# A change to a kernel

A Trainium2 kernel in raw Bass. Each change is traced through the code before it is run; then its result is given, and at the end why.

## The inputs

From the reference program:

~~~python
D_MODEL = 2048
BATCH = 1
SEQ = 256
DEPTH = 1
HEAD_DIM = 128
ATTN_WIDTH = 3 * D_MODEL // 4
N_ATTN_HEADS = ATTN_WIDTH // HEAD_DIM
ATTN_GROUPS = ((128, 1), (512, 4), (2048, 16))
N_GROUPS = len(ATTN_GROUPS)
HEADS_PER_GROUP = N_ATTN_HEADS // N_GROUPS
ATTN_OUT_WIDTH = HEADS_PER_GROUP * HEAD_DIM
BAND = 128
ROPE_THETA = 10000.0
POOL_WIDTH = D_MODEL // 4
POOL_WINDOWS = (2, 4, 8, 16)
POOL_GROUP = POOL_WIDTH // len(POOL_WINDOWS)
IN_WIDTH = 3 * ATTN_WIDTH + POOL_WIDTH + 2 * D_MODEL
PEER_HEADS = 8
PEER_QUERY_DIM = 256
PEER_HALF = PEER_QUERY_DIM // 2
PEER_N_KEYS = 128
PEER_N_EXPERTS = PEER_N_KEYS * PEER_N_KEYS
PEER_TOPK = 16
PEER_CHUNK = 128
EPS = 1e-6
CTX_LEN = 256
GRID_W = 64
DA_HEADS = 8
DA_HALF = HEAD_DIM // 2
MLA_HEADS = 8
MLA_NOPE = 128
MLA_ROPE = 64
MLA_V = 128
Q_RANK = 384
KV_RANK = 256
ROPE_DIM = 64
ROPE_BASE = 10000.0
D_FF = 5632
CONV_W = 3
N_MOD = 6
Q_BLOCK = 128
DA_WIDTH = DA_HEADS * HEAD_DIM
MLA_WIDTH = MLA_HEADS * MLA_V
def setup_inputs(seed=0):
    out = dict(first_inputs(seed))
    for name, value in second_inputs(seed + 1).items():
        if name != "x":
            out[name + "_2"] = value
    return out
def setup_inputs(seed=0):
    import zlib
    import numpy as np
    out = dict(_drawn_inputs(seed))
    spreads = {}
    factors = {'ada_b': 3.513,
     'norm1_g': 8.0,
     'pool_scale': 3.372,
     'norm2_g': 6.858,
     'final_g': 2.877,
     'norm1_w_2': 7.817,
     'q_norm_w_2': 8.0,
     'kv_norm_w_2': 8.0,
     'w_uq_2': 3.122,
     'lambda_q1_2': 4.538,
     'lambda_q2_2': 8.0,
     'lambda_k2_2': 8.0,
     'subln_w_2': 17.28,
     'norm2_w_2': 3.768,
     'conv_b_2': 8.0}
    for name, (base, spread) in spreads.items():
        noise = np.random.default_rng([zlib.crc32(name.encode()), seed]).standard_normal(out[name].shape)
        drawn = base * np.exp(spread * noise) if base else spread * noise
        out[name] = jnp.asarray(drawn.astype(out[name].dtype))
    for name, factor in factors.items():
        out[name] = (out[name] * factor).astype(out[name].dtype)
    return out
~~~

## The kernel

This version passes the check below. Parts that the changes do not touch are left out, as marked.

~~~python
from contextlib import ExitStack
import numpy as np
import concourse.bass as bass
from concourse import mybir
ALU = mybir.AluOpType
ACT = mybir.ActivationFunctionType
AX = mybir.AxisListType.X
F32 = mybir.dt.float32
F32R = mybir.dt.float32r
U32 = mybir.dt.uint32
P = 128
T = 256
D = 2048
KC = D // P
EPS = 1e-6
# ... lines 16 to 31 left out
CTX = 256
TA = CTX + T
H2 = 8
# ... lines 35 to 38 left out
RING = 4
BANKS = 4
U = 8
PIECES = 4
APART = 64 / 1024
DEEP = 2 * PIECES
PB = 4
OHT, OHB = 4, 4
TWO = 2
# ... lines 48 to 60 stand in the diff
MIX_AFTER = 35
SPLIT, USED = {}, {}
# ... lines 63 to 69 stand in the diff
    _t += _tiles * _pieces
    _n += _tiles * _pieces - _outs
CONST = {}
_t = 0
for _name, _n in (("mask0", 3 * P), ("mask1", 3 * T), ("cos1", T), ("sin1", T), ("perm1", P),
                  ("ident", P), ("cos2", T), ("sin2", T), ("perm2", P), ("iota", P), ("rcount", 4 * T), ("ones", P)):
# ... lines 76 to 87 left out
NORMS = (("a1", KC, T, D, True), ("kv", 2, TA, 2 * P, False), ("q", 3, T, 3 * P, False))
NORM_AT = {n[0]: i for i, n in enumerate(NORMS)}
RUN = {"b1": 0, "a2": 1, "ctx": 2, "b2": 3, "f2": 4}
# ... lines 91 to 93 left out
def before(name, what):
    ahead = NORMS[:NORM_AT[name]]
    if what == "squares":
        return sum(max(1, n[1] // 4) for n in ahead)
    if what == "scaled":
        return sum(n[1] for n in ahead)
    return sum(n[1] for n in ahead if n[4])
class Chain:
    def __init__(self, eng, sem):
        self.eng, self.sem, self.n, self.turn = eng, sem, 0, None
# ... lines 104 to 106 left out
    def sync(self):
        if self.turn is None:
            self.eng.wait_ge(self.sem, self.n)
        else:
            base, i, per = self.turn
            self.eng.wait_ge(self.sem, i * per + (base + self.n))
# ... lines 113 to 116 left out
        self.turn = (self.n, i, per)
        self.n = 0
    def leave(self, turns):
        base, _, per = self.turn
        assert self.n == per, (self.n, per)
        self.n, self.turn = base + per * turns, None
def build_program(nc, A, out):
    with ExitStack() as ctx:
# ... lines 125 to 138 left out
        rs = sb("rs", [P, TA])
# ... lines 140 to 142 left out
        cb = sb("cb", [P, 2, D])
# ... lines 144 to 146 left out
        ring_low = nc.alloc_sbuf_tensor_at("ring_low", [P, RING, D], F32R, offset=nc.lookup_mloc("ring").addr)[:]
        def split_room(name, kb, *shape):
            return nc.alloc_sbuf_tensor_at(name, [P, *shape], F32R, offset=arena_at + int(kb * 1024))[:]
        ps = ctx.enter_context(nc.psum_tensor("ps", [P, 8, 512], F32))
        gates_dram = nc.dram_tensor("gates_scratch", (NG, P, NBLK, 16 * BLK), F32, kind="Internal").ap()
        def room(kb, *shape, dt=F32):
            n = int(np.prod(shape))
            at = int(kb * 256)
            assert at + n <= 105 * 256, (kb, shape)
            v = arena[:, at:at + n]
            if dt is not F32:
                v = v.bitcast(dt)
            if len(shape) == 2:
                return v.rearrange("p (a b) -> p a b", a=shape[0])
            if len(shape) == 3:
                return v.rearrange("p (a b c) -> p a b c", a=shape[0], b=shape[1])
            return v
        def cst(name):
            return const[:, CONST[name][0]:CONST[name][1]]
        def vc(name):
            return vec[:, VEC[name][0]:VEC[name][1]]
# ... lines 168 to 217 left out
        X2 = nc.alloc_sbuf_tensor_at("x2", [P, KC, TA], F32, offset=arena_at + 81 * 1024)[:]
        X2L, X2H = split_room("x2_low", 81, KC, TA), split_room("x2_high", 49, KC, TA)
        W2 = split_room("w_parts_2", 113 + APART, DEEP, PB * P)
        q2 = room(0, H2, T)
        k2 = room(8, H2, TA)
        v2 = room(24, 4, H2 * P)
        cq = room(40, 3, T)
# ... lines 225 to 232 stand in the diff
        adaf = ada[:, :, :].rearrange("p a b -> p (a b)")
        prob = [adaf[:, 1024 * j:1024 * j + 1024].rearrange("p (a b) -> p a b", a=2) for j in range(3)]
        wt2 = [adaf[:, 3072 + 512 * j:3584 + 512 * j] for j in range(2)]
        rs8 = room(0, H2, T)
        sq8 = room(8, H2, T)
        ML, MH = split_room("heads_low", 16 + 2 * APART, KC, T), split_room("heads_high", 32 + 2 * APART, KC, T)
        WO2 = split_room("w_parts_out_2", APART, DEEP, PB * P)
        HH, HL = split_room("hidden_high", 32, FF, T), split_room("hidden_low", 92 + 2 * APART, FF, T)
        WF = split_room("w_parts_ff", 76 + APART, DEEP, PB * P)
        gp = [const[:, 264 * j:264 * j + T + 2] for j in range(2)]
        gc = [const[:, 528 + T * j:528 + T * (j + 1)] for j in range(2)]
        def rope_step(n):
            if n < 4:
# ... lines 246 to 256 stand in the diff
                if p == 6:
                    return None, i * (per // 4) + (OUTS["down"] + n)
                return i * (11 * per // 4) + (3 + USED["down"] + 11 * n + (p - 6 if p >= 7 else p - 5)), None
            if j == PIECES - 1:
                return None, i * per + (OUTS[stage_name] + u - 1)
            return i * (3 * per) + (USED[stage_name] + 3 * u + j - 2), None
        w_slot = [sem(f"w_slot{j}") for j in range(RING)]
        acc_full = sem("acc_full")
        acc_free = sem("acc_free")
# ... lines 266 to 280 left out
        squared = sem("squared")
        summed = sem("summed")
        var_ready = sem("var_ready")
        std_ready = sem("std_ready")
        scaled = sem("scaled")
        shifted = sem("shifted")
        rotated = sem("rotated")
        roped = sem("roped")
# ... lines 289 to 305 left out
        final_ready = sem("final_ready")
# ... lines 307 to 341 left out
        def _(sp):
            def load(slot, src, made, n=D):
                if made is not None:
                    sp.wait_ge(acc_full, made)
                sp.dma_start(ring[:, slot % RING, 0:n], src).then_inc(w_slot[slot % RING], 16)
            sp.dma_start(cb[:, 0, :], A["c"]).then_inc(c_in, 16)
            for t in range(32):
                if t >= 8:
                    sp.wait_ge(a0_used, t - 7)
                sp.dma_start(ada0[t % 8], A["ada"][t]).then_inc(a0_slot[t % 8], 16)
                if t == 8:
                    sp.dma_start(hT[:], A["x"]).then_inc(x_in, 16)
                if t == 16:
                    sp.dma_start(cst("ones"), A["const"][:, CONST["ones"][0]:]).then_inc(const_in, 16)
                    sp.dma_start(vec[:], A["vec"]).then_inc(const_in, 16)
            for u in range(RING):
                load(u, A["w_in"][u], None)
            sp.dma_start(const[:, 0:CONST["ones"][0]], A["const"][:, 0:CONST["ones"][0]]).then_inc(tables_in, 16)
            sp.dma_start(mixw, A["pool_mix"]).then_inc(tables_in, 16)
# ... lines 361 to 371 left out
            first = OUTS["peer"] + 1 - RING
            with sp.Fori(0, NG) as i:
                for u in range(32):
                    src = A["peer_down"] if u < 16 else A["peer_up"]
                    load(u, src[i * 16 + u % 16], i * 32 + (first + u))
            first = OUTS["q2"] + 1 - RING
            with sp.Fori(0, 3) as i:
                for u in range(U):
# ... lines 380 to 392 stand in the diff
                    load(u, A["w_up_2"][i * RING + u], i * RING + (first + u))
            for u in range(RING):
                load(u, A["w_down_2"][u], first + 88 + u, 11 * P)
            with sp.Fori(0, KC - 1) as i:
                for u in range(RING):
                    if u < 3:
                        sp.wait_ge(piece_used, i * 11 + (PIECES - 1 + USED["down"] + 3 * u + 3))
                    load(u, A["w_down_2"][i * 4 + (4 + u)], None if u < 3 else i + (OUTS["down"] + 1), 11 * P)
            for b in range(4):
                sp.wait_ge(final_ready, KC + 4 * (b + 1))
# ... lines 403 to 405 left out
        def _(pool_e):
            def ada_load(tile, slot, src):
                pool_e.wait_ge(a_free, tile + 1)
                pool_e.dma_start(ada[:, slot, :], src).then_inc(a_slot[slot], 16)
# ... lines 410 to 413 left out
            pool_e.wait_ge(acc_full, OUTS["wq"])
            pool_e.dma_start(keys, A["keys"]).then_inc(keys_in, 16)
# ... lines 416 to 423 left out
            pool_e.dma_start(cb[:, 0, :], A["c_2"]).then_inc(c2_in, 16)
            pool_e.dma_start(cb[:, 1, :], A["c_ctx_2"]).then_inc(c2_in, 16)
# ... lines 426 to 434 left out
            pool_e.wait_ge(acc_full, OUTS["peer"] + 32 * (NG - 1) + 16)
            pool_e.dma_start(ctxT, A["ctx"]).then_inc(ctx_in, 16)
        @block.scalar
        def _(act):
            ch = Chain(act, act_done)
            def act_fn(*a, **k):
                return nc.scalar.activation(*a, **k)
            def norm(name, src, sqd, dst, shift=None, cols=T, high_to=None, also_high=None):
                i, n = NORM_AT[name], NORMS[NORM_AT[name]][1]
                for b in range(max(1, n // 4)):
                    w = min(4, n)
                    act_fn(sqd[:, 4 * b:4 * b + w, :], src[:, 4 * b:4 * b + w, :], ACT.Square).then_inc(squared, 1)
                act.wait_ge(var_ready, i + 1)
                act_fn(rs[:, 0:cols], rs[:, 0:cols], ACT.Sqrt).then_inc(std_ready, 1)
                if shift is not None:
                    for k in range(n):
                        act.wait_ge(scaled, before(name, "scaled") + k + 1)
                        act_fn(dst[:, k, :] if high_to is None else high_to[:, k, :], dst[:, k, :], ACT.Identity,
                               bias=shift[:, k:k + 1]).then_inc(shifted, 1)
                if also_high is not None:
                    act.wait_ge(shifted, before(name, "shifted") + n)
                    for b in range(4):
                        act_fn(also_high[:, 4 * b:4 * b + 4, :], dst[:, 4 * b:4 * b + 4, :], ACT.Copy)\
                            .then_inc(xh_ready, 1)
# ... lines 459 to 465 left out
            def shift_high(name, z, x, xh, gain, shift, blocks=range(4)):
                at = KC * RUN[name]
# ... lines 468 to 474 left out
            def high(parts, stage_name, i, per, u, slot, n=PIECES * PB, pieces=PIECES, fresh=False):
# ... lines 476 to 517 left out
            for k in range(36):
# ... lines 519 to 522 left out
                else:
                    to = ga[:, k - 4, :] if k < 20 else gb[:, k - 20, :]
# ... lines 525 to 571 left out
            for n in range(16):
# ... lines 573 to 576 left out
                act.wait_ge(acc_full, o + 1)
# ... lines 578 to 581 left out
            for tb in range(2):
                act.wait_ge(cand_ready, tb + 1)
                act_fn(ids[:, 2, :].rearrange("p (h k) -> p h k", h=EH), cv, ACT.Exp).then_inc(gate_exp, 1)
                act.wait_ge(ids_turned, tb + 1)
# ... lines 586 to 598 left out
            act_fn(cb[:, 0, :], cb[:, 0, :], ACT.Silu).then_inc(c_silu, 1)
            act_fn(cb[:, 1, :], cb[:, 1, :], ACT.Silu).then_inc(c_silu, 1)
            act.wait_ge(g_stored[0], 16 + 16 * NBLK // 2)
            act.wait_ge(g_stored[1], 16 + 16 * NBLK // 2)
            def gelu(i, u):
                act.wait_ge(acc_full, i * 32 + (OUTS["peer"] + u + 1))
# ... lines 605 to 609 left out
                        tile_in("peer", i, 32, u + 1)
# ... lines 611 to 619 left out
            def squares_of(c):
                act.wait_ge(acc_free, BANKS + OUTS["peer"] + 32 * (NG - 1) + 16 + c + 1)
# ... lines 622 to 624 left out
                tile_in("peer", 0, 32, u)
# ... lines 626 to 632 left out
            act_fn(rs[:, T:2 * T], rs[:, T:2 * T], ACT.Sqrt).then_inc(root_first, 1)
            shift_high("a2", sq_h, X2[:, :, CTX:], X2H[:, :, CTX:], coef_f, mod2[:, 0:KC])
            act.wait_ge(ctx_in, 16)
            for b in range(4):
                square(sq_ctx[:, 4 * b:4 * b + 4, :], ctxT[:, 4 * b:4 * b + 4, :])
            def out_copy(o, to, n=T):
                act.wait_ge(acc_full, o + 1)
                src = ps[:, o % BANKS, 0:n]
# ... lines 641 to 646 stand in the diff
                if n + 1 < 30:
                    name, u = in2_tile(n + 1)
                    tile_in("in2", 0, 0, n + 1)
                    high(W2, name, 0, 0, u, (n + 1) % RING)
                if n == 2:
                    root("ctx")
# ... lines 653 to 658 stand in the diff
                    out_copy(OUTS[name] + u, q2[:, u, :]).then_inc(acc_free, 1)
                elif name == "k2":
                    out_copy(OUTS[name] + u, k2[:, u, :], TA).then_inc(acc_free, 1)
                elif name == "c2":
                    to = ckv[:, u, :] if u < 2 else kr if u == 2 else cq[:, u - 3, :]
                    out_copy(OUTS[name] + u, to, TA if u < 3 else T).then_inc(acc_free, 1)
                elif u % 2:
                    act.wait_ge(acc_full, OUTS[name] + u + 1)
# ... lines 667 to 680 stand in the diff
                two = u < 16
                act.wait_ge(max_ready, 8 + 1 + u + 1)
                for j in range(2 if two else 1):
                    c = 4 * (u % 3) + j
                    ins = act_fn(prob[u % 3][:, j, :], ps[:, 2 * (u % 3) + j, :], ACT.Exp,
# ... lines 686 to 693 left out
            def stage_out(u):
                head, qb = u // 2, u % 2
                act.wait_ge(o_ready, 8 + u + 1)
                cols, src = slice(qb * P, (qb + 1) * P), ps[:, 7, (u % 2) * P:(u % 2 + 1) * P]
                if u >= 16:
                    act_fn(mix[:, head, cols], src, ACT.Copy).then_inc(mix_raw, 1)
                    act_fn(MH[:, head, cols], src, ACT.Copy).then_inc(o_copied, 1)
                else:
                    act_fn(mix[:, head, cols], src, ACT.Copy).then_inc(o_copied, 1)
            stage_exp(0)
            for s in range(32 + 1):
# ... lines 705 to 710 left out
                if s in (17, 18):
                    four = slice(4 * (s - 17), 4 * (s - 17) + 4)
                    act.wait_ge(o_copied, 8 + 16)
                    act_fn(sq8[:, four, :], mix[:, four, :], ACT.Square).then_inc(sub_sq, 1)
                if s == 23:
                    act.wait_ge(sub_var, 2)
                    act_fn(rs8, rs8, ACT.Sqrt).then_inc(sub_std, 1)
# ... lines 718 to 722 left out
                    tile_in("wo2", 0, 0, 0)
                    high(WO2, "wo2", 0, 0, 0, 0)
            for n in range(1, KC + 3):
                if n < 16:
                    tile_in("wo2", 0, 0, n)
                    high(WO2, "wo2", 0, 0, n, n % RING)
                elif n < 18:
                    tile_in("up", 0, U, n - 16)
# ... lines 731 to 733 left out
                if n >= 3:
                    c = n - 3
                    act.wait_ge(acc_free, BANKS + OUTS["wo2"] + c + 1)
# ... lines 737 to 739 left out
            def gate_row(i, p):
                act.wait_ge(acc_full, i * U + (OUTS["up"] + 2 * p + 1))
# ... lines 742 to 750 left out
                        tile_in("up", i, U, u + 1)
# ... lines 752 to 759 left out
            def down_high(i, u):
                act.wait_ge(w_slot[u % RING], i * (16 * 16 // RING) + 16 * ((TILES["down"] + u) // RING + 1))
# ... lines 762 to 765 left out
            for u in range(16):
                down_high(3, u)
                if u in (2, 4, 6):
                    c = 2 * (u - 2)
                    act.wait_ge(acc_free, BANKS + OUTS["down"] + c + 4)
                    square(X[:, c:c + 4, :], hT[:, c:c + 4, :])
                if u in (9, 13):
                    c = 12 + (u - 9) // 4
                    act.wait_ge(acc_free, BANKS + OUTS["down"] + c + 1)
                    square(X[:, c, :], hT[:, c, :])
            root_table()
            for c in (14, 15):
                act.wait_ge(acc_free, BANKS + OUTS["down"] + c + 1)
                square(X[:, c, :], hT[:, c, :])
            root("f2")
        @block.tensor
        def _(pe):
            mm = nc.tensor.matmul
# ... lines 784 to 794 stand in the diff
                    ins = mm(to, ring[:, slot % RING, (at + k) * P:(at + k + 1) * P], moving(k),
                             start=(k == 0), stop=(k == n - 1))
                return ins
            def one(tile, o, emit):
                pe.wait_ge(w_slot[tile % RING], 16 * (tile // RING + 1))
# ... lines 800 to 807 left out
            def piece(to, parts, m, wait, slot, at, first, n, high, low, k_all):
                pe.wait_ge(lo_ready, wait)
                for b in range(n):
                    k = first + b
                    w_high = parts[:, m, b * P:(b + 1) * P]
                    w_low = ring_low[:, slot, (at + b) * P:(at + b + 1) * P]
                    mm(to, w_high, high(k), start=(k == 0), stop=False)
# ... lines 815 to 825 stand in the diff
                    pe.wait_ge(xl_ready, x_low + j + 1)
                    for t in range(2):
                        if j == 0:
                            bank(OUTS[name] + t)
                        ins = piece(to[t], parts, PIECES * t + j,
                                    i * (per * PIECES) + (16 + SPLIT[name] + PIECES * t + j + 1),
                                    t, PB * j, PB * j, PB, high, low, KC)
                        if j == PIECES - 1:
                            ins.then_inc(acc_full, 1)
# ... lines 835 to 843 left out
            def split_summed(name, parts, high, low, run):
                for u in range(16):
                    bank(OUTS[name] + u)
                    split_tile(name, 0, 0, u, ps[:, (OUTS[name] + u) % BANKS, 0:T], parts,
                               lambda k: high[:, k, :], lambda k: low[:, k, :])
                    if u >= 2:
# ... lines 850 to 856 stand in the diff
                        pe.wait_ge(lo_ready, i * (per * PIECES) + (16 + SPLIT[name] + PIECES * u + j + 1))
                        for tb in range(tbs):
                            to, tok = bank_of(tb), slice(tb * P, (tb + 1) * P)
                            for b in range(2):
# ... lines 861 to 867 stand in the diff
                                ins = mm(to, high[:, k, tok], w_low, start=False, stop=(k == KC - 1),
                                         skip_group_check=True)
                        ins.then_inc(piece_used if j < PIECES - 1 else acc_full, 1)
            pe.wait_ge(const_in, 32)
            norm_sum("a1", X, KC)
# ... lines 873 to 880 left out
            for m in range(HEADS // 2):
# ... lines 882 to 884 left out
                for n in (2 * m, 2 * m + 1):
                    if n >= 2:
                        pe.wait_ge(roped, n - 1)
                    mm(ps[:, 4 + n % 2, :], cst("perm1"), qk[:, 2 * n:2 * n + 2, :], start=True, stop=True)\
                        .then_inc(rotated, 1)
            def s1(u):
                hs, qb = u // 2, u % 2
                if u == 0:
                    pe.wait_ge(roped, 12)
# ... lines 894 to 923 left out
            for k in range(36):
                o = OUTS["gate"] + k + (4 if k > MIX_AFTER else 0)
                one(TILES["gate"] + k, o,
                    lambda s, b: blocks(ps[:, b, 0:T], s, KC, lambda c: X[:, c, :]).then_inc(acc_full, 1))
                if k == MIX_AFTER:
                    pe.wait_ge(pooled, 1)
                    for g in range(4):
                        o = OUTS["gate"] + MIX_AFTER + 1 + g
                        bank(o)
                        mm(ps[:, o % BANKS, 0:T], mixw[:, g, :], pads[2][:, g, PAD:], start=True, stop=True)\
                            .then_inc(acc_full, 1)
# ... lines 935 to 944 left out
            for t in range(8):
                src = attn if t % 2 == 0 else pool
                pe.wait_ge(w_slot[t % RING], 16 * ((TILES["branch"] + t) // RING + 1))
                for n in range(4):
                    o = OUTS["branch"] + 4 * t + n
                    bank(o)
                    blocks(ps[:, o % BANKS, 0:T], t, 4, lambda c: src[:, c, :], at=4 * n).then_inc(acc_full, 1)
# ... lines 952 to 974 left out
            for tb in range(2):
                pe.wait_ge(ids_ready, tb + 1)
                if tb:
                    pe.wait_ge(ids_copied, tb)
# ... lines 979 to 990 left out
            def expert_tile(i, u):
                pe.wait_ge(acc_free, i * 32 + (OUTS["peer"] + u + 1))
                xh, xl = (XH, XL) if u < 16 else (ATH, ATL)
                for j in range(PIECES):
                    if u == 16:
                        pe.wait_ge(at_ready, i * 16 + (PB * (j + 1) + TWO))
# ... lines 997 to 999 left out
                    ins.then_inc(piece_used if j < PIECES - 1 else acc_full, 1)
# ... lines 1001 to 1005 left out
                    expert_tile(i, u)
            for u in range(32):
                expert_tile(NG - 1, u)
                if u >= 18:
# ... lines 1010 to 1020 stand in the diff
                sum_squares("ctx", c, c // 4 + 1, sq_ctx, last=(c == KC - 1))
            for u in range(2, 8):
# ... lines 1023 to 1044 stand in the diff
                for n in range(8):
                    o = OUTS["ukv"] + 8 * t + n
                    bank(o)
                    if t == 0:
                        ins = blocks(ps[:, o % BANKS, :], tile, 2, lambda k: ckv[:, k, :], at=2 * n)
# ... lines 1050 to 1069 stand in the diff
                    pe.wait_ge(roped, 12 + 13)
                if u >= 3:
                    pe.wait_ge(exp_ready, 8 + u - 2)
                cols = slice(qb * P, (qb + 1) * P)
                if u < 16:
# ... lines 1075 to 1121 left out
            def up_tiles(i, first):
                for u in range(first, U):
                    pe.wait_ge(acc_free, i * U + (OUTS["up"] + 2 * (u // 2) + 2))
                    for j in range(PIECES):
# ... lines 1126 to 1128 left out
                        ins.then_inc(piece_used if j < PIECES - 1 else acc_full, 1)
# ... lines 1130 to 1133 left out
            def down_tiles(i, last=False):
                for n in range(4):
                    pe.wait_ge(acc_free, i * 4 + (OUTS["down"] + n + 1))
                    for p in range(12):
# ... lines 1138 to 1142 left out
                        ins.then_inc(piece_used if p < 11 else acc_full, 1)
# ... lines 1144 to 1153 left out
        def _(dve):
            ch = Chain(dve, dve_done)
            vv = nc.vector
            def ada_row(slot, wait, c_row, to):
                dve.wait_ge(a_slot[slot], wait)
                vv.tensor_tensor_reduce(ada[:, slot, :], ada[:, slot, :], c_row, 1.0, 0.0, ALU.mult, ALU.add,
# ... lines 1160 to 1170 stand in the diff
                for k in range(n):
                    vv.scalar_tensor_tensor(dst[:, k, :], src[:, k, :], gain[:, k:k + 1], rs[:, 0:cols],
                                            ALU.mult, ALU.mult).then_inc(scaled, 1)
                dve.wait_ge(scaled, before(name, "scaled") + n)
            def gain_of(scale, g):
                ch.link(vv.scalar_tensor_tensor(coef[:], scale, 1.0, g, ALU.add, ALU.mult))
            def mean(name):
                dve.wait_ge(sum_ready, RUN[name] + 1)
                vv.tensor_scalar(rs[:, 0:T], ps[:, 4, 0:T], 1.0 / D, EPS, ALU.mult, ALU.add).then_inc(mean_ready, 1)
# ... lines 1180 to 1209 left out
            def low(parts, ready, u, slot, n=PIECES * PB, pieces=PIECES):
                for j in range(pieces):
                    w = min(PB, n - PB * j) * P
                    m = (pieces * u + j) % DEEP
                    cols = slice(j * PB * P, j * PB * P + w)
# ... lines 1215 to 1242 left out
            def rope(step, rot_n, bankn, chunk, w, a, b, cos, sin):
                dve.wait_ge(rotated, rot_n + 1)
                ch.tick(vv.tensor_tensor(a, ps[:, bankn, 0:w].rearrange("p (a b) -> p a b", b=T), sin, ALU.mult))
                ch.link(vv.tensor_tensor(b, chunk, cos, ALU.mult))
                vv.tensor_tensor(chunk, a, b, ALU.add).then_inc(roped, 1)
                dve.wait_ge(roped, rot_n + 1)
            def both(name, n):
                return cst(name).unsqueeze(1).broadcast_to([P, n, T])
            dve.wait_ge(tables_in, 32)
            at = 56
# ... lines 1253 to 1267 left out
            def pool_rows():
# ... lines 1269 to 1271 left out
                for level in range(4):
                    to = pads[1 + level % 2]
# ... lines 1274 to 1355 left out
            for n in range(2, 16 + 4):
                if n < 16:
                    low(WP, SPLIT["wq"] + PIECES * n + 1, n, n % RING)
                if n >= 4:
                    h, tb = (n - 4) // 2, n % 2
# ... lines 1361 to 1406 left out
            with dve.Fori(0, NBLK) as i:
                for j in range(OHB):
                    tok = bass.ds(i * 16 + OHT * j, OHT)
                    dve.wait_ge(g_full, i * OHB + (j + 1))
                    many = iota.unsqueeze(1).broadcast_to([P, OHT, P])
# ... lines 1412 to 1425 left out
            def expert_out(i, u):
                dve.wait_ge(acc_full, i * 32 + (OUTS["peer"] + 16 + u + 1))
                vv.scalar_tensor_tensor(hT[:, u, :], ps[:, u % BANKS, 0:T], mod1[:, 80 + u:81 + u], hT[:, u, :],
                                        ALU.mult, ALU.add).then_inc(acc_free, 1)
            def peer_turn(i, last=False):
                for u in range(1, 33):
# ... lines 1432 to 1446 left out
                    if r is not None:
                        m = r // 2 if r < 8 else r - 4
                        slot = m % 2
                        dve.wait_ge(a_slot[slot], i * 96 + 16 * ((64 + m) // 2 + 1))
# ... lines 1451 to 1453 left out
                        else:
                            vv.tensor_tensor_reduce(ada[:, slot, :], ada[:, slot, :], cb[:, 0, :], 1.0, 0.0,
                                                    ALU.mult, ALU.add, modt[:, m:m + 1]).then_inc(a_free, 1)
# ... lines 1457 to 1465 left out
                dve.wait_ge(acc_free, i * 32 + (BANKS + OUTS["peer"] + 32))
# ... lines 1467 to 1477 left out
            peer_turn(NG - 1, last=True)
            dve.wait_ge(sum_ready, RUN["a2"] + 1)
            ch.link(vv.tensor_scalar(rs[:, T:2 * T], ps[:, 4, 0:T], 1.0 / D, EPS, ALU.mult, ALU.add))
            vv.scalar_tensor_tensor(rs[:, 0:T], rs[:, T:2 * T], EPS * D, ps[:, 5, 0:T], ALU.mult, ALU.add)\
# ... lines 1482 to 1487 stand in the diff
            for n in range(2, 30):
                low(W2, SPLIT["q2"] + PIECES * n + 1, n, n % RING)
                if n == 2:
                    mean("ctx")
# ... lines 1492 to 1495 left out
                if n in (5, 6):
                    for b in range(2 * (n - 5), 2 * (n - 5) + 2):
                        x_low("ctx", X2[:, :, 0:CTX], X2H[:, :, 0:CTX], X2L[:, :, 0:CTX], b)
                if n == 8:
                    dve.wait_ge(root_first, 1)
                    ch.link(vv.reciprocal(rs[:, T:2 * T], rs[:, T:2 * T]))
# ... lines 1502 to 1525 stand in the diff
                dve.wait_ge(s_ready, 8 + u + 1)
                if u >= 3:
                    dve.wait_ge(p_ready, 8 + u - 2)
                m = small[:, 4 * (u % 3):4 * (u % 3) + two]
                ch.link(vv.tensor_reduce(m, ps[:, b:b + two, :], AX, ALU.max))
                vv.tensor_scalar(m, m, -(SM_DA if two == 2 else SM_MLA), None, ALU.mult).then_inc(max_ready, 1)
            def prob2(u):
# ... lines 1533 to 1537 left out
                if two == 2:
# ... lines 1539 to 1541 left out
                    vv.scalar_tensor_tensor(w[:, 0, :], w[:, 0, :], small[:, s0:s0 + 1], w[:, 1, :],
                                            ALU.mult, ALU.add).then_inc(p_ready, 1)
# ... lines 1544 to 1557 left out
            for s in range(32):
# ... lines 1559 to 1561 left out
                if s in (20, 22):
# ... lines 1563 to 1566 left out
                    vv.tensor_scalar(rs8[:, 4 * b + 2:4 * b + 4, :].rearrange("p a b -> p (a b)"), ps[:, 3, :],
                                     1.0 / P, EPS, ALU.mult, ALU.add).then_inc(sub_var, 1)
# ... lines 1569 to 1586 left out
            for n in range(1, 17):
                low(WO2 if n < 15 else WF, SPLIT["wo2"] + PIECES * (n + 1) + 1, n + 1, (n + 1) % RING)
                c, o = n - 1, OUTS["wo2"] + n - 1
                dve.wait_ge(acc_full, o + 1)
# ... lines 1591 to 1635 left out
                vv.scalar_tensor_tensor(hT[:, c, :], ps[:, (OUTS["down"] + n) % BANKS, 0:T],
                                        mod2[:, bass.ds(i * 4 + 80 + n, 1)] if not isinstance(i, int) else
                                        mod2[:, 4 * i + 80 + n:4 * i + 81 + n], hT[:, c, :],
                                        ALU.mult, ALU.add).then_inc(acc_free, 1)
# ... lines 1640 to 1653 left out
            for c in range(KC):
                vv.scalar_tensor_tensor(hT[:, c, :], hT[:, c, :], vc("final_w_2")[:, c:c + 1], rs[:, 0:T],
                                        ALU.mult, ALU.mult).then_inc(final_ready, 1)
def tiled(w):
    k, n = w.shape
    return w.reshape(k // P, P, n // P, P).transpose(2, 1, 0, 3).reshape(n // P, P, k)
def tiled_values(w):
    k, n = w.shape
    return w.reshape(2, KC // 2, P, n // (2 * P), 2 * P).transpose(3, 0, 2, 1, 4).reshape(n // P, P, k)
# ... lines 1663 to 1667 left out
def constants():
# ... lines 1669 to 1693 left out
    low = p % 32 < 16
# ... lines 1695 to 1700 left out
def kernel(**inputs):
# ... lines 1702 to 1707 left out
    for name, (lo, hi) in VEC.items():
# ... lines 1709 to 1715 left out
    def wide(w, n):
        t = tiled(w)
        return t.reshape(t.shape[0] // n, n, P, t.shape[2]).transpose(0, 2, 1, 3).reshape(-1, P, n * t.shape[2])
    wa, wp = wide(a["w_attn_branch"][0], 4), wide(a["w_pool_branch"][0], 4)
    w1, w2 = a["w_in"][0], a["w_in_2"][0]
    zeros = np.zeros((D, 64), np.float32)
# ... lines 1722 to 1728 stand in the diff
    arrays = {
        "x": chunks(a["x"][0]),
        "ctx": chunks(a["ctx_2"][0]),
        "c": spread(a["c"]),
        "c_2": spread(a["c_2"]),
# ... lines 1734 to 1737 left out
        "ada": np.concatenate([rows1, rows2[order]], axis=0),
        "w_in": np.concatenate([tiled(w1[:, :3072]), tiled_values(w1[:, 3072:4608]), tiled(w1[:, 4608:])], axis=0),
        "w_branch": np.stack([wa, wp], axis=1).reshape(8, P, D),
        "w_out": tiled(a["w_out"][0]),
        "peer_wq": tiled(a["peer_wq"][0]),
# ... lines 1743 to 1749 stand in the diff
        "w_up_2": tiled(up),
        "w_down_2": down,
    }
    arrays = {k: np.ascontiguousarray(v) for k, v in arrays.items()}
    nc = bacc.Bacc("TRN2", target_bir_lowering=False, num_devices=1)
    A = {k: nc.dram_tensor(f"in_{k}", v.shape, F32, kind="ExternalInput").ap() for k, v in arrays.items()}
# ... lines 1756 to 1759 left out
~~~

## The check

Each version is built for the chip and then run in the instruction-level simulator with its race detector on. The run must end, and the outputs must be finite and agree with the reference within bounds. A version can fail by a data race, a semaphore race, a deadlock, NaN or inf, wrong values, a read of memory that it has not written, or a refusal by the build. The simulator fills memory that was never written with NaN and refuses most reads of bytes that still belong to an earlier tile.

## Change 1, to the kernel above

~~~diff
--- before.py
+++ after.py
@@ -48,13 +48,13 @@
 TILES = {}
 _t = 0
 for _name, _n in (("qk", 24), ("v", 12), ("gate", 36), ("branch", 8), ("wo", 16), ("wq", 16),
-                  ("peer", 256), ("in2", 30), ("ukv", 2), ("uq", 4), ("wo2", 16), ("up", 88), ("down", 64)):
+                  ("peer", 256), ("in2", 30), ("uq", 4), ("ukv", 2), ("wo2", 16), ("up", 88), ("down", 64)):
     TILES[_name] = _t
     _t += _n
 OUTS = {}
 _t = 0
 for _name, _n in (("qk", 24), ("v", 12), ("gate", 40), ("branch", 32), ("wo", 16), ("wq", 16),
-                  ("peer", 256), ("q2", 8), ("k2", 8), ("v2", 8), ("c2", 6), ("ukv", 16), ("uq", 16),
+                  ("peer", 256), ("q2", 8), ("c2", 6), ("k2", 8), ("v2", 8), ("uq", 16), ("ukv", 16),
                   ("wo2", 16), ("up", 88), ("down", 16), ("end", 0)):
     OUTS[_name] = _t
     _t += _n
@@ -63,7 +63,7 @@
 _t = _n = 0
 for _name, _tiles, _pieces, _outs in (("qk", 24, 4, 24), ("v", 12, 4, 12), ("wo", 16, 4, 16),
                                       ("wq", 16, 4, 16), ("peer", 256, 4, 256), ("q2", 8, 4, 8),
-                                      ("k2", 8, 4, 8), ("v2", 8, 4, 8), ("c2", 6, 4, 6), ("wo2", 16, 4, 16),
+                                      ("c2", 6, 4, 6), ("k2", 8, 4, 8), ("v2", 8, 4, 8), ("wo2", 16, 4, 16),
                                       ("up", 88, 4, 88),
                                       ("down", 64, 3, 16)):
     SPLIT[_name], USED[_name] = _t, _n
@@ -225,8 +225,10 @@
         ckv = room(43, 2, TA)
         kr = room(47 + 2 * APART, TA)
         vm = room(49 + 2 * APART, 4, H2 * P)
-        sq2 = room(65 + 2 * APART, 4, T)
-        rope2 = [room(65 + 2 * APART + 2 * j, 2, T) for j in range(2)]
+        spare2 = cb[:, 1, 64:]
+        sq_kv = spare2[:, 0:2 * TA].rearrange("p (a b) -> p a b", a=2)
+        sq_q = spare2[:, 2 * TA:2 * TA + 3 * T].rearrange("p (a b) -> p a b", a=3)
+        rope2 = [spare2[:, 2 * T * j:2 * T * (j + 1)].rearrange("p (a b) -> p a b", a=2) for j in range(2)]
         kn = room(72, H2, TA)
         qm = room(88, 2 * H2, T)
         mix = cb[:, :, :].rearrange("p a (b c) -> p (a b) c", c=T)
@@ -246,11 +248,14 @@
                 return q2[:, 2 * n:2 * n + 2, :], 2 * T
             if n < 8:
                 return k2[:, 2 * (n - 4):2 * (n - 4) + 2, CTX:], 2 * T
-            if n < 12:
-                return qm[:, H2 + 2 * (n - 8):H2 + 2 * (n - 8) + 2, :], 2 * T
-            return kr[:, CTX:].unsqueeze(1), T
+            if n == 8:
+                return kr[:, CTX:].unsqueeze(1), T
+            return qm[:, H2 + 2 * (n - 9):H2 + 2 * (n - 9) + 2, :], 2 * T
         def in2_tile(n):
-            return ("q2", "k2", "v2", "c2")[n // 8], n % 8
+            for name, many in (("q2", 8), ("c2", 6), ("k2", 8), ("v2", 8)):
+                if n < many:
+                    return name, n
+                n -= many
         def at_free(stage_name, i, per, u, j):
             if stage_name == "down":
                 n, p = u // 4, 3 * (u % 4) + j
@@ -380,13 +385,14 @@
                     load(u, A["w_in_2"][i * U + u], i * U + (first + u))
             for u in range(24, 30):
                 load(u, A["w_in_2"][u], first + u)
+            for t in range(4):
+                load(TILES["uq"] + t, A["w_uq_2"][t], first + 30 + t, 12 * P)
             for t in range(2):
-                load(TILES["ukv"] + t, A["w_ukv_2"][t], first + 30 + t)
-            for t in range(4):
-                load(TILES["uq"] + t, A["w_uq_2"][t], OUTS["ukv"] if t < 2 else OUTS["ukv"] + 8 * (t - 1), 12 * P)
+                load(TILES["ukv"] + t, A["w_ukv_2"][t], OUTS["uq"] + 4 * (t + 1))
             for t in range(16):
                 load(TILES["wo2"] + t, A["w_o_2"][t],
-                     OUTS["uq"] + 4 * (t + 1) if t < RING else OUTS["wo2"] + t + 1 - RING)
+                     (OUTS["uq"] + 12, OUTS["uq"] + 16, OUTS["ukv"] + 8, OUTS["ukv"] + 16)[t] if t < RING
+                     else OUTS["wo2"] + t + 1 - RING)
             first = OUTS["up"] + 1 - RING
             with sp.Fori(0, 88 // RING) as i:
                 for u in range(RING):
@@ -641,6 +647,9 @@
                 if len(to.shape) == 3:
                     src = src.rearrange("p (a b) -> p a b", a=to.shape[1])
                 return act_fn(to, src, ACT.Copy)
+            def root_of(name, cols):
+                act.wait_ge(var_ready, NORM_AT[name] + 1)
+                act_fn(rs[:, 0:cols], rs[:, 0:cols], ACT.Sqrt).then_inc(std_ready, 1)
             for n in range(31):
                 if not n:
                     continue
@@ -653,6 +662,10 @@
                 if n in (4, 5):
                     shift_high("ctx", ctxT, X2[:, :, 0:CTX], X2H[:, :, 0:CTX], coef, modc[:, 0:KC],
                                range(2 * (n - 4), 2 * (n - 4) + 2))
+                if n == 18:
+                    root_of("kv", TA)
+                if n == 19:
+                    root_of("q", T)
                 name, u = in2_tile(n - 1)
                 bank_at = (OUTS[name] + u) % BANKS
                 if name == "q2":
@@ -667,14 +680,15 @@
                     act_fn(v2[:, :, (u // 2) * T:(u // 2 + 1) * T],
                            ps[:, bank_at - 1:bank_at + 1, :].rearrange("p a (b c) -> p (a b) c", c=T), ACT.Copy)\
                         .then_inc(acc_free, 2)
-            act.wait_ge(acc_free, BANKS + OUTS["ukv"])
-            norm("kv", ckv, kn[:, 0:2, :], None, cols=TA)
-            norm("q", cq, sq2[:, 0:3, :], None)
+                if n == 15:
+                    act.wait_ge(acc_free, BANKS + OUTS["c2"] + 6)
+                    act_fn(sq_kv, ckv, ACT.Square).then_inc(squared, 1)
+                    act_fn(sq_q, cq, ACT.Square).then_inc(squared, 1)
+            for n in range(16):
+                out_copy(OUTS["uq"] + n, qm[:, (n + 8) % 16, :], T).then_inc(acc_free, 1)
             for n in range(16):
                 to = kn[:, n, :] if n < 8 else vm[:, :, (n - 8) * P:(n - 7) * P]
                 out_copy(OUTS["ukv"] + n, to, TA).then_inc(acc_free, 1)
-            for n in range(16):
-                out_copy(OUTS["uq"] + n, qm[:, n, :], T).then_inc(acc_free, 1)
             act.wait_ge(max_ready, 8 + 1)
             act_fn(small[:, 12:14], small[:, 12:14], ACT.Exp).then_inc(lam_exp, 1)
             def stage_exp(u):
@@ -784,11 +798,11 @@
             ones, ident = cst("ones"), cst("ident")
             def bank(o):
                 pe.wait_ge(acc_free, o + 1)
-            def norm_sum(name, sqd, n, cols=T):
+            def norm_sum(name, sqd, n, cols=T, b=4):
                 for k in range(n):
                     if k % 4 == 0:
                         pe.wait_ge(squared, before(name, "squares") + k // 4 + 1)
-                    ins = mm(ps[:, 4, 0:cols], ones, sqd[:, k, :], start=(k == 0), stop=(k == n - 1))
+                    ins = mm(ps[:, b, 0:cols], ones, sqd[:, k, :], start=(k == 0), stop=(k == n - 1))
                 ins.then_inc(summed, 1)
             def blocks(to, slot, n, moving, at=0):
                 for k in range(n):
@@ -815,11 +829,11 @@
                     mm(to, w_high, low(k), start=False, stop=False)
                     ins = mm(to, w_low, high(k), start=False, stop=(k == k_all - 1))
                 return ins
-            def split_tile(name, i, per, u, to, parts, high, low):
+            def split_tile(name, i, per, u, to, parts, high, low, slot=None):
                 for j in range(PIECES):
                     ins = piece(to, parts, (PIECES * u + j) % DEEP,
                                 i * (per * PIECES) + (16 + SPLIT[name] + PIECES * u + j + 1),
-                                u % RING, PB * j, PB * j, PB, high, low, KC)
+                                u % RING if slot is None else slot, PB * j, PB * j, PB, high, low, KC)
                     ins.then_inc(piece_used if j < PIECES - 1 else acc_full, 1)
             def split_pair(name, i, per, parts, to, high, low, x_low):
                 for j in range(PIECES):
@@ -850,7 +864,7 @@
                         sum_squares(run, u - 2, u - 1, sq1)
                 for c in (KC - 2, KC - 1):
                     sum_squares(run, c, c + 1, sq1, last=(c == KC - 1))
-            def split_values(name, i, per, m, bank_of, parts, high, low, tbs):
+            def split_values(name, i, per, m, bank_of, parts, high, low, tbs, turn=0):
                 for t in range(2):
                     u = 2 * m + t
                     for j in range(PIECES):
@@ -861,7 +875,7 @@
                                 k = 8 * t + 2 * j + b
                                 cols = slice(b * 2 * P, (b + 1) * 2 * P)
                                 w_high = parts[:, (PIECES * u + j) % DEEP, cols]
-                                w_low = ring_low[:, u % RING, j * PB * P + cols.start:j * PB * P + cols.stop]
+                                w_low = ring_low[:, (u + turn) % RING, j * PB * P + cols.start:j * PB * P + cols.stop]
                                 mm(to, high[:, k, tok], w_high, start=(k == 0 and tb % 2 == 0), stop=False,
                                    skip_group_check=True)
                                 mm(to, low[:, k, tok], w_high, start=False, stop=False, skip_group_check=True)
@@ -1010,11 +1024,6 @@
                     sum_both(u - 18)
             for c in (14, 15):
                 sum_both(c)
-            def loop_in2(name, turn):
-                with pe.Fori(0, 2) as i:
-                    for u in range(4):
-                        pe.wait_ge(acc_free, i * 4 + (OUTS[name] + u + 1))
-                        turn(i, u)
             x_high, x_low = (lambda k: X2H[:, k, CTX:]), (lambda k: X2L[:, k, CTX:])
             split_pair("q2", 0, 0, W2, [ps[:, t, 0:T] for t in range(2)], x_high, x_low, X_LOW["a2"])
             for c in range(KC):
@@ -1023,22 +1032,48 @@
                 bank(OUTS["q2"] + u)
                 split_tile("q2", 0, 0, u, ps[:, u % BANKS, 0:T], W2, x_high, x_low)
             pe.wait_ge(xl_ready, X_LOW["ctx"] + 4)
-            loop_in2("k2", lambda i, u: split_tile("k2", i, 4, u, ps[:, u, :], W2, lambda k: X2H[:, k, :],
-                                                   lambda k: X2L[:, k, :]))
-            with pe.Fori(0, 2) as i:
-                for m in range(2):
-                    pe.wait_ge(acc_free, i * 4 + (OUTS["v2"] + 2 * m + 2))
-                    split_values("v2", i, 4, m, lambda tb: ps[:, 2 * m + tb // 2, (tb % 2) * T:(tb % 2 + 1) * T],
-                                 W2, X2H, X2L, 4)
             for n in range(6):
                 o, lo = OUTS["c2"] + n, 0 if n < 3 else CTX
                 bank(o)
                 split_tile("c2", 0, 0, n, ps[:, o % BANKS, 0:TA - lo], W2, lambda k: X2H[:, k, lo:],
-                           lambda k: X2L[:, k, lo:])
-            norm_sum("kv", kn[:, 0:2, :], 2, TA)
-            pe.wait_ge(var_ready, NORM_AT["kv"] + 1)
-            norm_sum("q", sq2, 3)
-            pe.wait_ge(scaled, before("q", "scaled"))
+                           lambda k: X2L[:, k, lo:], n % RING)
+            for n in range(8):
+                o = OUTS["k2"] + n
+                bank(o)
+                split_tile("k2", 0, 0, n, ps[:, o % BANKS, :], W2, lambda k: X2H[:, k, :], lambda k: X2L[:, k, :],
+                           (14 + n) % RING)
+                if n == 2:
+                    norm_sum("kv", sq_kv, 2, TA)
+                    norm_sum("q", sq_q, 3, b=5)
+            def turn_rope(n):
+                if n >= 2:
+                    pe.wait_ge(roped, 12 + n - 1)
+                src, w = rope_step(n)
+                mm(ps[:, 4 + n % 2, 0:w], cst("perm2"), src, start=True, stop=True).then_inc(rotated, 1)
+            for m in range(4):
+                bank(OUTS["v2"] + 2 * m + 1)
+                split_values("v2", 0, 0, m,
+                             lambda tb: ps[:, (OUTS["v2"] + 2 * m + tb // 2) % BANKS, (tb % 2) * T:(tb % 2 + 1) * T],
+                             W2, X2H, X2L, 4, turn=22)
+                if m == 0:
+                    pe.wait_ge(acc_free, BANKS + OUTS["v2"])
+                    pe.wait_ge(var_ready, NORM_AT["q"] + 1)
+                turn_rope(2 * m)
+                turn_rope(2 * m + 1)
+            pe.wait_ge(scaled, before("q", "scaled") + 3)
+            for t in range(4):
+                tile = TILES["uq"] + t
+                pe.wait_ge(w_slot[tile % RING], 16 * (tile // RING + 1))
+                for n in range(4):
+                    o = OUTS["uq"] + 4 * t + n
+                    bank(o)
+                    blocks(ps[:, o % BANKS, 0:T], tile, 3, lambda k: cq[:, k, :], at=3 * n).then_inc(acc_full, 1)
+                if t == 1:
+                    turn_rope(8)
+                if t > 1:
+                    pe.wait_ge(acc_free, BANKS + OUTS["uq"] + 8)
+                    turn_rope(2 * t + 5)
+                    turn_rope(2 * t + 6)
             for t in range(2):
                 tile = TILES["ukv"] + t
                 pe.wait_ge(w_slot[tile % RING], 16 * (tile // RING + 1))
@@ -1050,20 +1085,7 @@
                     else:
                         ins = tokens_first(tile % RING, o % BANKS, ckv, 2, 4, at=2 * n)
                     ins.then_inc(acc_full, 1)
-            pe.wait_ge(scaled, before("q", "scaled") + 3)
-            for t in range(4):
-                tile = TILES["uq"] + t
-                pe.wait_ge(w_slot[tile % RING], 16 * (tile // RING + 1))
-                for n in range(4):
-                    o = OUTS["uq"] + 4 * t + n
-                    bank(o)
-                    blocks(ps[:, o % BANKS, 0:T], tile, 3, lambda k: cq[:, k, :], at=3 * n).then_inc(acc_full, 1)
             pe.wait_ge(acc_free, BANKS + OUTS["wo2"])
-            for n in range(13):
-                if n >= 2:
-                    pe.wait_ge(roped, 12 + n - 1)
-                src, w = rope_step(n)
-                mm(ps[:, 4 + n % 2, 0:w], cst("perm2"), src, start=True, stop=True).then_inc(rotated, 1)
             def s2(u):
                 h, qb = (u // 2) % 8, u % 2
                 if u == 0:
@@ -1160,11 +1182,11 @@
                                         to).then_inc(a_free, 1)
             def ada_static(tile, to):
                 ada_row(tile % 2, 16 * ((tile - 32) // 2 + 1), cb[:, 0, :], to)
-            def norm(name, src, dst, gain, shift_cols=None, cols=T):
+            def norm(name, src, dst, gain, shift_cols=None, cols=T, b=4):
                 i = NORM_AT[name]
                 _, n, _, width, _ = NORMS[i]
                 dve.wait_ge(summed, i + 1)
-                vv.tensor_scalar(rs[:, 0:cols], ps[:, 4, 0:cols], 1.0 / width, EPS, ALU.mult, ALU.add)\
+                vv.tensor_scalar(rs[:, 0:cols], ps[:, b, 0:cols], 1.0 / width, EPS, ALU.mult, ALU.add)\
                     .then_inc(var_ready, 1)
                 dve.wait_ge(std_ready, i + 1)
                 ch.link(vv.reciprocal(rs[:, 0:cols], rs[:, 0:cols]))
@@ -1482,6 +1504,11 @@
                 .then_inc(mean_ready, 1)
             invert("a2")
             split_unit("a2", hT, sq_h, X2[:, :, CTX:], X2H[:, :, CTX:], X2L[:, :, CTX:])
+            def turn_rope(n):
+                src, w = rope_step(n)
+                m = w // T
+                rope(n, 12 + n, 4 + n % 2, src, w, rope2[0][:, 0:m, :], rope2[1][:, 0:m, :],
+                     both("cos2", m), both("sin2", m))
             def to_next(c):
                 vv.scalar_tensor_tensor(hT[:, c, :], hT[:, c, :], vc("final_g")[:, c:c + 1], rs[:, T:2 * T],
                                         ALU.mult, ALU.mult).then_inc(final_ready, 1)
@@ -1502,24 +1529,28 @@
                 if 10 <= n < 18:
                     to_next(2 * n - 20)
                     to_next(2 * n - 19)
+                if n == 19:
+                    norm("kv", ckv, ckv, vc("kv_norm_w_2"), cols=TA)
+                if n == 20:
+                    norm("q", cq, cq, vc("q_norm_w_2"), b=5)
+                if n in (25, 27, 29):
+                    turn_rope(n - 25)
+                    turn_rope(n - 24)
+            turn_rope(6)
+            turn_rope(7)
             dve.wait_ge(final_ready, KC)
-            norm("kv", ckv, ckv, vc("kv_norm_w_2"), cols=TA)
-            norm("q", cq, cq, vc("q_norm_w_2"))
             for j in range(2):
                 ch.tick(vv.tensor_tensor_reduce(vc(f"lambda_q{j + 1}_2"), vc(f"lambda_q{j + 1}_2"),
                                                 vc(f"lambda_k{j + 1}_2"), 1.0, 0.0, ALU.mult, ALU.add,
                                                 small[:, 12 + j:13 + j]))
             ch.sync()
             dve.sem_inc(max_ready, 1)
+            for n in range(8, 13):
+                turn_rope(n)
             dve.wait_ge(lam_exp, 1)
             ch.link(vv.tensor_tensor(small[:, 14:15], small[:, 13:14], small[:, 12:13], ALU.subtract))
             ch.link(vv.tensor_scalar(small[:, 14:15], small[:, 14:15], -LAMBDA_INIT, None, ALU.add))
             dve.wait_ge(acc_free, BANKS + OUTS["wo2"])
-            for n in range(13):
-                src, w = rope_step(n)
-                m = w // T
-                rope(n, 12 + n, 4 + n % 2, src, w, rope2[0][:, 0:m, :], rope2[1][:, 0:m, :],
-                     both("cos2", m), both("sin2", m))
             def max2(u):
                 two = 2 if u < 16 else 1
                 b = 2 * (u % 3)
@@ -1722,7 +1753,7 @@
     w2 = np.concatenate([w2[:, :3072], w2[:, 3456:3712], w2[:, 3712:], zeros, w2[:, 3072:3456]], axis=1)
     uq = a["w_uq_2"][0].reshape(384, H2, 192)
     uq_rope = np.concatenate([uq[:, :, P:], np.zeros((384, H2, 64), np.float32)], axis=2)
-    uq = np.concatenate([uq[:, :, :P].reshape(384, -1), uq_rope.reshape(384, -1)], axis=1)
+    uq = np.concatenate([uq_rope.reshape(384, -1), uq[:, :, :P].reshape(384, -1)], axis=1)
     ukv = a["w_ukv_2"][0].reshape(256, H2, 2, P).transpose(0, 2, 1, 3).reshape(256, 2 * D // 2)
     up = a["w_up_2"][0].reshape(D, 2, FF, P).transpose(0, 2, 1, 3).reshape(D, 2 * FF * P)
     down = tiled(a["w_down_2"][0]).reshape(KC, P, 4, 11 * P).transpose(0, 2, 1, 3).reshape(4 * KC, P, 11 * P)
@@ -1743,7 +1774,8 @@
         "keys": a["peer_keys"][0].transpose(3, 0, 1, 2).reshape(P, KC, NKEY),
         "peer_down": a["peer_down"][0].reshape(NKEY, NKEY, KC, P).transpose(1, 3, 2, 0).reshape(NKEY, P, D),
         "peer_up": a["peer_up"][0].reshape(NKEY, NG, 16, KC, P).transpose(1, 3, 0, 2, 4).reshape(NKEY, P, D),
-        "w_in_2": np.concatenate([tiled(w2[:, :2048]), tiled_values(w2[:, 2048:3072]), tiled(w2[:, 3072:])], axis=0),
+        "w_in_2": np.concatenate([tiled(w2[:, :1024]), tiled(w2[:, 3072:]), tiled(w2[:, 1024:2048]),
+                                  tiled_values(w2[:, 2048:3072])], axis=0),
         "w_ukv_2": wide(ukv, 8),
         "w_uq_2": wide(uq, 4),
         "w_o_2": tiled(a["w_o_2"][0]),
~~~

### Trace

1. Hunks in diff order.
 - `TILES`, `OUTS`, `SPLIT`/`USED`: c2 moves before k2, uq before ukv.
 - `sq2`, `rope2` go from arena to `spare2 = cb[:, 1, 64:]`; `sq_kv`, `sq_q` are new.
 - `rope_step`, `in2_tile`: new orders.
 - sp: uq loads before ukv; four wo2 waits change.
 - act: `root_of` at n=18, 19; squares at n=15; uq copies first, to `qm[(n + 8) % 16]`.
 - pe: `norm_sum` takes bank `b`; `split_tile` takes `slot`, `split_values` takes `turn`; c2, k2, v2 run unrolled; rotations go between tiles.
 - dve: norms at n=19, 20; ropes at 25, 27, 29 and after.
 - host: `w_in_2` and `uq` columns reordered.

2. Numbers. TILES: in2=368, uq=398, ukv=402, wo2=404. OUTS: q2=396, c2=404, k2=410, v2=418, uq=426, ukv=442, wo2=458. Before, ukv was 426 and uq 442, and wo2 is unchanged at 458.

3. Are ring slots reloaded too early? uq tiles use slots 2,3,0,1 with waits first+30..33 = 423..426, which is tiles 26..29 of in2 done. ukv uses slots 2,3 with waits 430 and 434, uq tiles 0 and 1 done. wo2 uses slots 0,1,2,3 with waits 438, 442, 450, 458: uq tile 2, uq tile 3, ukv tile 0, ukv tile 1. Each matches the slot's last reader.

4. Do low and high parts meet in the same slot? DVE uses `n % RING` with n global. PE: c2 starts at 8, so n%4 is right; k2 uses (14+n)%4; v2 uses (u+22)%4. Parts index (4u+j)%8 depends on parity only, and the starts 8, 14 and 22 are all even. SPLIT follows the same order, so `lo_ready` counts run on without a gap.

5. PSUM. k2 starts in bank 2. v2 m=0 writes banks 2,3 and m=1 writes 0,1. Act at odd u takes `bank_at - 1:bank_at + 1`, so (2,3) for u=1 and (0,1) for u=3. `bank(OUTS["v2"] + 2 * m + 1)` covers both. Banks 4 and 5 carry the two sums; the first rotation there follows `var_ready >= NORM_AT["q"] + 1`, which DVE raises when bank 5 is read, after bank 4. No conflict.

6. Host layout. w2 columns after the permutation: q 0:1024, k 1024:2048, v 2048:3072, kv/rope/q ranks 3072 on. The new concatenation is q, c2, k, v: 8+6+8+8 = 30 tiles. The uq rope half comes first and lands in qm 8..15. Both agree with the readers.

7. `spare2` has 2048-64 = 1984 elements; `sq_kv` plus `sq_q` take 1024+768 = 1792. `rope2` overlays `sq_kv`, and DVE first writes it at n=25, after the norms waited on `summed`. Closed.

8. Do the waits close a cycle? Sums come after k2 tile 2, in2 tile 16; squares are issued by act at n=15, after the copy of in2 tile 13. DVE at n=19 needs only tile 17 done; act at n=18 has already issued high(19). The root for kv waits for the var from DVE n=19. At n=25 DVE has low(25), so it needs tile 23 done, and PE issues rotations 0 and 1 right after 23. Rotation 2 on PE needs `roped >= 13`, raised at DVE n=25. Rotations 6 and 7 meet the two calls after the loop; 8..12 meet the last DVE loop. No cycle appears.

9. The c2 copies now land before k2 and v2 are computed. Do cq, ckv, kr overlap anything k2 and v2 still read? cq is 40..43 KiB, ckv 43..47. `kr = room(47 + 2 * APART, TA)`: 2*APART = 128 B and TA = 512 fp32 = 2048 B, so bytes 48256..50304 of the arena. `X2H = split_room("x2_high", 49, KC, TA)` begins at 49*1024 = 50176. Overlap: 50176..50304, 128 bytes, that is X2H[:, 0, 0:32], the first 32 context tokens of feature chunk 0. The line that sets `arena_at` is left out. The layout speaks for it being the arena's start: MH begins at 32 KiB+128 B, so its chunk 15 starts exactly where kr does.

10. Who read those bytes in the old order? kr was written by the copy of c2 tile 2, and the only later in2 tiles were c2 3..5, with `lo = CTX`: columns 256 on. The overlap was dead then. In the new order k2 reads `X2H[:, k, :]` with all 512 columns, and v2 reads `high[:, k, tok]` for four token blocks, tok 0:128 among them. Both come after c2.

11. Is it a race or a settled order? The kr copy frees output 406, so `acc_free` reaches 4+407 = 411. The first k2 tile waits `bank(410)`, acc_free >= 411. So kr's write is ordered before every k2 read. c2 tiles 3..5, which run beside the copy, read only columns 256 on, and c2 tiles 0..2 were complete by the `acc_full` wait. No unordered overlap arises; the overwrite is certain on every schedule.

12. Effect. kr[:, 480:512] stands where X2H[:, 0, 0:32] should be, while X2L keeps the old residual. Nothing refills X2H: its ctx blocks come from `shift_high("ctx", ...)` at n=4, 5 only. So all eight k2 heads and all of v2 for context tokens 0..31 take a wrong 128-feature slice out of 2048. The values are finite: projections of normalised data. These keys and values feed the differential attention heads of every query, so the error spreads to every output row.

13. Remaining places. Act writes of qm (88..104 KiB) and kn come only after uq outputs, hence after the last X2L read. The rotation of k2 chunks waits `BANKS + OUTS["v2"]`, all k2 copies done. `rs[:, T:2 * T]` is used by `to_next` up to n=17 on DVE, and the kv variance overwrites it at n=19 on the same queue; DVE in-order issue alone is not a data fence, but this is a write after reads with `low(W2, ...)` work between.

14. Weighing: slots, counts, banks and host order hold, and no cycle is found. The one certain fault is kr overwriting 128 bytes per partition of X2H before k2 and v2 read them. Being ordered by `acc_free`, it should show as finite wrong values. Left open are the hidden `arena_at` line and the check's tolerance, though a kernel with split high/low products suggests a tight bound.

Verdict before the run: it gives wrong values (chance of passing: 10 in 100).

### Result

The version read memory that it had not written, or went out of bounds.

~~~text
RuntimeError: Attempt to read data for sbuf tensor x2_high_63 (id: 35) accessed memory that's potentially conflicting with
  - arena (line 126, 
~~~

## Trying a fix

Step 9 names this fault, and steps 10 and 11 its order: the read of `x2_high_63` meets bytes last written through `arena`, those of `kr` past 49 KiB. The message is cut after `line 126,`. The repair must hold `kr` outside `X2H` until v2 ends. Moving `kr` down would meet `MH` chunk 14.

~~~diff
--- before.py
+++ after.py
@@ -228,5 +228,6 @@
         spare2 = cb[:, 1, 64:]
         sq_kv = spare2[:, 0:2 * TA].rearrange("p (a b) -> p a b", a=2)
-        sq_q = spare2[:, 2 * TA:2 * TA + 3 * T].rearrange("p (a b) -> p a b", a=3)
+        sq_q = k2[:, 4:7, 0:T]
+        kr_raw = spare2[:, 2 * TA:3 * TA]
         rope2 = [spare2[:, 2 * T * j:2 * T * (j + 1)].rearrange("p (a b) -> p a b", a=2) for j in range(2)]
         kn = room(72, H2, TA)
@@ -674,5 +675,5 @@
                     out_copy(OUTS[name] + u, k2[:, u, :], TA).then_inc(acc_free, 1)
                 elif name == "c2":
-                    to = ckv[:, u, :] if u < 2 else kr if u == 2 else cq[:, u - 3, :]
+                    to = ckv[:, u, :] if u < 2 else kr_raw if u == 2 else cq[:, u - 3, :]
                     out_copy(OUTS[name] + u, to, TA if u < 3 else T).then_inc(acc_free, 1)
                 elif u % 2:
@@ -680,5 +681,7 @@
                     act_fn(v2[:, :, (u // 2) * T:(u // 2 + 1) * T],
                            ps[:, bank_at - 1:bank_at + 1, :].rearrange("p a (b c) -> p (a b) c", c=T), ACT.Copy)\
-                        .then_inc(acc_free, 2)
+                        .then_inc(acc_free, 2 if u < 7 else 1)
+                    if u == 7:
+                        act_fn(kr, kr_raw, ACT.Copy).then_inc(acc_free, 1)
                 if n == 15:
                     act.wait_ge(acc_free, BANKS + OUTS["c2"] + 6)
~~~

`kr` is now written only after `acc_full` of the last v2 tile, so no read of `X2H` follows it. `kr_raw` takes 1024..1535 of `spare2`, clear of `sq_kv` and `rope2`; `sq_q` is summed before k2 heads 4..6 are copied. The last v2 copy and the `kr` copy give one count each, so the total stays, and rotation 8 waits for both. Left-out aliases, or a second fault that the first one hid, remain the risk. Chance of passing: 73 in 100.

The patched version failed with a data race.

~~~text
RaceCondition: Single-core race (core 0)
WRITE(rs) without proper synchronization with prior op READ(rs) which is DVE instruction #2995, but this WRITE is only synchronized with DVE instructions through #2993.
Prior Instruction I-21332 : DVE TensorScalarPtr out=[dt.float32@hT_set+3840:[[4096, 128], [1, 256]]] in=[dt.float32@hT_set+3840:[[4096, 128], [1, 256]], dt.float32@vec_set+143:[[730, 128], [1, 1]], dt.float32@rs_set+256:[[512, 128], [1, 256]]] op0=AluOpType.mult reverse0=False op1=AluOpType.mult reverse1=False apply_transpose=False is_tensor_scalar_addr=False is_scalar_tensor_tensor=True is_tensor_tensor_scan=False negate_second_output=False  update:S[final_ready]++1
[cut]
~~~

### A second try, on top of the first

The first fault is gone, and a race that it hid now shows. Prior instruction I-21332 is `to_next(15)` on DVE: it writes `hT` from 3840, which is 15 * 256, reads `rs` from 256 and raises `final_ready`. The racing write of `rs` is, likely, the kv variance, `vv.tensor_scalar(rs[:, 0:cols], ...)` with `cols=TA`, since the text is cut before it. DVE is synchronised there only through #2993, while that read is #2995. Before the change, `dve.wait_ge(final_ready, KC)` stood ahead of both norms; the change put `norm("kv", ...)` at n == 19 inside the loop and left the wait behind it. Step 13 took queue order and the work between as enough. The repair has to put that wait ahead of the kv norm; the q norm follows it.

~~~diff
--- before.py
+++ after.py
@@ -1534,4 +1534,5 @@
                     to_next(2 * n - 19)
                 if n == 19:
+                    dve.wait_ge(final_ready, KC)
                     norm("kv", ckv, ckv, vc("kv_norm_w_2"), cols=TA)
                 if n == 20:
~~~

All 16 calls of `to_next` are issued by n == 17, so `final_ready` reaches KC without help from another engine and the wait cannot deadlock. It covers every read of `rs[:, T:2 * T]` before the kv variance is written. The q norm follows the kv norm's own wait on `scaled`. The risk left is a later race that this one hid, in the rotations or the `kr` copy, whose surroundings are partly left out. Chance of passing: 77 in 100.

The patched version passed the check.

The run shows neither the refused read nor the race; the patched version was not run on a chip. The second message is cut before it names the racing write, but the one added wait ahead of the kv norm removed the race, which bears out that the write was the kv variance. Both faults are cured. The price is a second ACT copy for `kr`, which is filled only after v2, and `sq_q` moves from `spare2` to `k2[:, 4:7, 0:T]`. The later `dve.wait_ge(final_ready, KC)` is now redundant. "Moving `kr` down would meet `MH` chunk 14" holds for the addresses; whether their uses clash rests on left-out lines.

## Why change 1 failed

The simulator refuses most reads through one tensor of bytes that a write through another has taken over. That rule comes from the check's text and the message, not from a skill page. In the old order, c2 tiles 3 to 5 alone followed the copy into `kr`, and they read from column `CTX` on.

The second fault has its own rule: on one engine too, here DVE, the race detector wants a wait that covers the read, or an explicit drain, between a read and a later overwrite of the same bytes. Before the change, the wait for `final_ready` at `KC` stood ahead of both norms. No run shows whether a chip would return a wrong value from this second fault.

On a chip the first fault would do harm as well: by the code's addresses, k2 and v2 would multiply `kr` data in place of activations for 32 context tokens. This was not run.

The trace in hindsight. Steps 9 to 11 found the exact 128 bytes, their writer and their readers. Step 14 went wrong: "being ordered by `acc_free`, it should show as finite wrong values". It took the effect that step 12 describes for what the simulator would report, as if the simulator returned whatever bytes lie at an address. It also called this "the one certain fault" and so missed the race on `rs`. `arena` (through `room`) and `x2_high` (through `alloc_sbuf_tensor_at`) are separate names over the same room, so the refusal comes before any comparison of values.

Step 9 rested on the left-out `arena_at` line; the message confirms the overlap.

Step 13 saw the two uses of `rs` and let them pass. "`low(W2, ...)` work between" is no completion wait, and step 1 did not list the wait that the move of the norms leaves behind. The first try did not look for it either.

To carry over. When a reorder moves a write ahead of reads in an arena of overlapping named tensors, add up each buffer's end in bytes, since an overlap that was dead in the old order may now be read. If the bytes were written under another tensor's name, expect this simulator to refuse the read before any values are compared. When a call moves up, list the waits that it passes and carry along those that guard its writes, even on the same engine.
